# A change to a kernel

A Trainium2 kernel in Tile. Each change is traced through the code before it is run; then its result is given, and at the end why.

## The inputs

From the reference program:

~~~python
D_MODEL = 1024
BATCH = 1
SEQ = 1024
DEPTH = 2
CHUNK = 64
N_META = 16
Q_BLOCK = 128
HEAD_DIM = 64
DIFF_WIDTH = D_MODEL // 2
FOX_WIDTH = D_MODEL - DIFF_WIDTH
DIFF_HEADS = DIFF_WIDTH // (2 * HEAD_DIM)
FOX_HEADS = FOX_WIDTH // HEAD_DIM
ROT_DIM = HEAD_DIM // 4
ROPE_THETA = 500000.0
RMS_EPS = 1e-6
SUBLN_EPS = 1e-5
COL_SIZES = (DIFF_WIDTH, DIFF_WIDTH, DIFF_WIDTH, DIFF_WIDTH,
             FOX_WIDTH, FOX_WIDTH, FOX_WIDTH, FOX_HEADS, FOX_WIDTH)
D_IN = 4 * DIFF_WIDTH + 4 * FOX_WIDTH + FOX_HEADS
kernel_name = "hymba_diff_fox_streaming_trunk"
_drawn_inputs = setup_inputs
def setup_inputs(seed: int = 0) -> dict:
    key = jax.random.key(seed)
    ks = jax.random.split(key, 12)
    f32 = jnp.float32
    return {
        "x": jax.random.normal(ks[0], (BATCH, SEQ, D_MODEL), f32),
        "meta_tokens": jax.random.normal(ks[1], (N_META, D_MODEL), f32),
        "norm_gain": 1.0 + 0.02 * jax.random.normal(ks[2], (DEPTH, D_MODEL), f32),
        "w_in": jax.random.normal(ks[3], (DEPTH, D_MODEL, D_IN), f32) * D_MODEL ** -0.5,
        "forget_bias": 0.1 * jax.random.normal(ks[4], (DEPTH, FOX_HEADS), f32),
        "lambda_q1": 0.1 * jax.random.normal(ks[5], (DEPTH, HEAD_DIM), f32),
        "lambda_k1": 0.1 * jax.random.normal(ks[6], (DEPTH, HEAD_DIM), f32),
        "lambda_q2": 0.1 * jax.random.normal(ks[7], (DEPTH, HEAD_DIM), f32),
        "lambda_k2": 0.1 * jax.random.normal(ks[8], (DEPTH, HEAD_DIM), f32),
        "subln_gain": 1.0 + 0.02 * jax.random.normal(ks[9], (DEPTH, 2 * HEAD_DIM), f32),
        "w_out": jax.random.normal(ks[10], (DEPTH, D_MODEL, D_MODEL), f32) * D_MODEL ** -0.5,
        "final_gain": 1.0 + 0.02 * jax.random.normal(ks[11], (D_MODEL,), f32),
    }
def setup_inputs(seed=0):
    import zlib
    import numpy as np
    out = dict(_drawn_inputs(seed))
    spreads = {}
    factors = {'forget_bias': 4.019, 'subln_gain': 6.388, 'final_gain': 2.829}
    for name, (base, spread) in spreads.items():
        noise = np.random.default_rng([zlib.crc32(name.encode()), seed]).standard_normal(out[name].shape)
        drawn = base * np.exp(spread * noise) if base else spread * noise
        out[name] = __import__('jax').numpy.asarray(drawn.astype(out[name].dtype))
    for name, factor in factors.items():
        out[name] = (out[name] * factor).astype(out[name].dtype)
    return out
~~~

## The kernel

This version passes the check below. Parts that the changes do not touch are left out, as marked.

~~~python
import math
from contextlib import ExitStack
import concourse.bass as bass
import concourse.tile as tile
from concourse import mybir
from concourse._compat import with_exitstack
F32 = mybir.dt.float32
F32R = mybir.dt.float32r
BF16 = mybir.dt.bfloat16
I32 = mybir.dt.int32
AF = mybir.ActivationFunctionType
ALU = mybir.AluOpType
P = 128
D = 1024
KT = D // P
N_META = 16
SEQ = 1024
T = N_META + SEQ
HD = 64
RMS_EPS = 1e-6
SUBLN_EPS = 1e-5
BIG = 1e30
SCALE = HD ** -0.5
BS = [0, 80, 208, 336, 464, 592, 720, 848, 976]
BE = BS[1:] + [T]
NB = 9
CS = [0, 336, 720]
CE = [336, 720, T]
CW = 384
WB, XB, QB, EB, AB, GB, OB, TCB = 8, 4, 8, 6, 2, 3, 3, 3
MW = 512
TB, SB = 2, 3
HIA = [1, 1, 0, 1, 1, 1, 1, 1, 0, 1, 1, 0]
LOP = [1, 1, 1, 1, 1, 1, 0, 0, 0, 1, 1, 0]
ORDER = ("k0 q0 k1 q1 | g0 k2 v1 q2 | g1 k3 q3 | g2 v2 k4 q4 | g3 k5 q5 | g4 v3 h k6 q6 | k7 q7 g5 | "
         "g6 g7")
START = "T0 S0 N0 x2 S1 T1 N1 v v v v v v S2 T2 N2 v v v v v v"
COL, TRAN, TURN = 0.458e-3, 0.109, 0.088
LS, LSC, LT, L1S, LROT, LFOX = ((1.9, 0.0033), (3.4, 0.0042)), 0.7, 2.4, 4.87, 8.0, 5.61
OT1, OT2, OT3, OW, OL = 2.46, 4.57, 2.54, 7.53, 4.52
CMAX, SLACK, RMIN, RMAX, STEP, FR0, FR1 = 3.17, 0.4, 0.03, 2.52, 2, 2, 2
COST = {"k": 11.4, "q": 11.4, "g": 11.4, "v": 25.7, "h": 0.0}
FADD = [0.0, 0.0, 0.0, 0.0, 0.0, 0.0, 0.0, 20.0]
ATT = [26.3] * 4 + [36.0] * 4
DQ, DK, DV, DG, FQ, FK, FV, FF, FG = 0, 512, 1024, 1536, 2048, 2560, 3072, 3584, 3592
C_ID, C_U, C_DM, C_DM0 = 0, 128, 256, 256 + T
C_END = C_DM0 + 80
SHUF = list(range(8, 16)) + list(range(8)) + list(range(16, 32))
def pieces(n):
    k = -(-n // 512)
    w = -(-n // k)
    w += w % 2
    out, a = [], 0
    while a < n:
        b = min(n, a + w)
        out.append((a, b))
        a = b
    return out
@with_exitstack
def trunk_kernel(ctx, tc, x, meta, norm_gain, w_in, fbias, lq1, lk1, lq2, lk2,
                 subln, w_out, fgain, cst, cstb, rope, out):
    nc = tc.nc
    depth = w_in.shape[0]
    cp = ctx.enter_context(tc.tile_pool(name="cp", bufs=1))
    sb = ctx.enter_context(tc.tile_pool(name="sb", bufs=1))
    ps = ctx.enter_context(tc.tile_pool(name="ps", bufs=1, space=bass.MemoryType.PSUM))
    dr = ctx.enter_context(tc.tile_pool(name="dr", bufs=1, space=bass.MemoryType.DRAM))
    dma = nc.sync.dma_start
    ident = cp.tile([P, P], F32, name="ident")
    cb16 = cp.tile([P, 2 * P], BF16, name="cb16")
    identb, trib = cb16[:, 0:P], cb16[:, P:2 * P]
    dm = cp.tile([P, MW], BF16, name="dm")
    dm0 = cp.tile([P, 80], BF16, name="dm0")
    for t, r, a in ((dm, 64, MW - 64), (dm0, N_META, N_META)):
        nc.gpsimd.memset(t, 0.0)
        nc.gpsimd.memset(t[0:r, a:], BIG)
    ng = cp.tile([P, depth, KT], F32, name="ng")
    sg = cp.tile([P, depth], F32, name="sg")
    fb = cp.tile([P, depth, 8], F32, name="fb")
    ones = cp.tile([P, 1], F32, name="ones")
    nc.vector.memset(ones, 1.0)
    zero1 = cp.tile([P, 1], F32, name="zero1")
    nc.vector.memset(zero1, 0.0)
    neglam = cp.tile([P, depth], F32, name="neglam")
    sgs = [cp.tile([P, 1], F32, name=f"sgs{l}") for l in range(depth)]
    fgc = cp.tile([P, KT], F32, name="fgc")
    qls = [[cp.tile([P, CE[c] - CS[c]], F32R, name=f"ql{c}{s}") for s in range(2)]
           for c in range(3)]
    ats = [cp.tile([P, 2 * CW + 192], F32R, name=f"at{i}") for i in range(AB)]
    AH, AL = 128, CW + 192
    dma(out=ident, in_=cst[:, C_ID:C_ID + P])
    for t in ats:
        nc.gpsimd.memset(t[:, 0:AH].bitcast(F32), 0.0)
        nc.gpsimd.memset(t[:, AL - 64:AL].bitcast(F32), 0.0)
    for c in range(3):
        for s in range(2):
            nc.gpsimd.memset(qls[c][s][64 - 64 * s:128 - 64 * s, :].bitcast(F32), 0.0)
    nc.scalar.activation(zero1, zero1, AF.Copy)
    def st(tag, w, dt=F32, bufs=None):
        bufs = bufs or {"tc": TCB}.get(tag, 3)
        return sb.tile([P, w], dt, name=tag, tag=tag, bufs=bufs)
    def big(tag, bufs, dt=F32):
        return sb.tile([P, T], dt, name=tag, tag=tag, bufs=bufs)
    def load_constants():
        dma(out=sg, in_=subln.rearrange("l p -> p l"))
        dma(out=fgc, in_=fgain.rearrange("(k p) -> p k", p=P))
        dma(out=cb16, in_=cstb)
        dma(out=fb, in_=fbias.rearrange("(o l) h -> o l h", o=1).to_broadcast([P, depth, 8]))
        for l in range(depth):
            lam_init = 0.8 - 0.6 * math.exp(-0.3 * l)
            nc.vector.tensor_scalar(sgs[l], sg[:, l:l + 1], 0.5 * (1.0 - lam_init), None, ALU.mult)
            lt = st("tc", CW)
            for i, a in enumerate((lq1, lk1, lq2, lk2)):
                dma(out=lt[:, i * HD:(i + 1) * HD], in_=a[l:l + 1, :].to_broadcast([P, HD]))
# ... lines 115 to 123 left out
    hscr = dr.tile([KT, P, T], F32, name="hscr")
    oscr = dr.tile([depth, 3, KT, P, CW], F32, name="oscr")
    nscr = dr.tile([depth, 4, T], F32, name="nscr")
    cscr = dr.tile([depth, 8, T], F32, name="cscr")
    class Clock:
        t = 0.0
        kind = 0
        evicted = [0.0] * SB
        def add(self, kind, t):
            self.t += t + TURN * (kind != self.kind)
            self.kind = kind
        def scored(self):
            self.evicted = self.evicted[1:] + [max(self.t, self.evicted[-1]) + LSC]
    pe = Clock()
    const = {}
    when = {}
    def mm(o, a, b, start, stop, passes=1):
        n = math.prod(b.shape[1:])
        nc.tensor.matmul(o, a, b, start=start, stop=stop)
        pe.add(b.dtype == BF16, max(n * passes * COL, 0.056))
    def tr(o, a, idn):
        nc.tensor.transpose(o, a, idn)
        pe.add(2, TRAN)
    def drive(steps):
        t0 = pe.t
        for _ in steps:
            if pe.t == t0:
                pe.t += 0.5
            t0 = pe.t
    def rsqrt_small(xs, n, rows):
        i = sb.tile([P, 36], I32, name="rsi", tag="rsi", bufs=1)
        y = sb.tile([P, 36], I32, name="rsy", tag="rsy", bufs=2)
        t = sb.tile([P, 36], F32, name="rst", tag="rst", bufs=1)
# ... lines 157 to 165 left out
    def proj_ps(tag="pj"):
        return ps.tile([P, 512], F32, name=tag, tag=tag, bufs={"pj": 2, "sc": SB, "tp": TB}[tag])
    def att_ps():
        return ps.tile([P, 512], F32, name="tp", tag="tp", bufs=TB)
    def bcast_rows(rs, c):
        pt = proj_ps()
        for b in range(3):
            j = 3 * c + b
            n = BE[j] - BS[j]
            o = BS[j] - CS[c]
            mm(pt[:, o:o + n], rs[:n, b:b + 1].to_broadcast([n, P]), ident[:n, :n], True, True, 4)
        return pt
    def row_sums(srcs, c, scale, eps):
# ... lines 179 to 192 left out
    def load_w(src, k, cols):
        n = sum(b - a for a, b in cols)
        kk = 2 if n == P else 1
        sg_ = sb.tile([P, kk, n], F32, name="wst", tag="wst", bufs=XB)
# ... lines 197 to 201 left out
        hi = sb.tile([P, kk, n], F32R, name="whi", tag="whi", bufs=WB)
        lo = sb.tile([P, kk, n], F32R, name="wlo", tag="wlo", bufs=WB)
# ... lines 204 to 211 left out
    def load_w_all(src, cols):
        out_, k = [], 0
        while k < KT:
            r = load_w(src, k, cols)
            out_ += r
            k += len(r)
        return out_
    def skip(l, c):
        return N_META if l == depth - 1 and c == 0 else 0
    def mtile(ws, act, c, box, o=0):
        w = CE[c] - CS[c]
        while act[c] is None:
            yield True
        hi, lo = act[c]
        pt = proj_ps()
        box.append(pt)
        n = 0
        for k in range(KT):
            wh, wl = ws[k]
            for a, b in ((wh, hi), (wl, hi), (wh, lo)):
                mm(pt[:, o:w], a, b[:, k, o:w], n == 0, n == 3 * KT - 1)
                n += 1
            if k % STEP == STEP - 1 and k < KT - 1:
                yield
    def hc_tiles():
        a = sb.tile([P, 9 * 256], F32, name="hc", tag="v", bufs=3)
        b = sb.tile([P, T], F32, name="hcb", tag="kt", bufs=4)
        return a, b
    def hc_view(hc, c, k):
        w = CE[c] - CS[c]
        a, b = hc
        return a[:, k * w:(k + 1) * w] if k < 6 else b[:, (k - 6) * w:(k - 5) * w]
    def hc_load(hc, c):
        w = CE[c] - CS[c]
        for t_, lo, hi in ((hc[0], 0, 6), (hc[1], 6, 8)):
            dma(out=t_[:, 0:(hi - lo) * w].rearrange("p (k w) -> p k w", w=w),
                in_=hscr[lo:hi, :, CS[c]:CE[c]].rearrange("k p w -> p k w"))
    def hc_store(hc, c):
        w = CE[c] - CS[c]
        for t_, lo, hi in ((hc[0], 0, 6), (hc[1], 6, 8)):
            dma(out=hscr[lo:hi, :, CS[c]:CE[c]].rearrange("k p w -> p k w"),
                in_=t_[:, 0:(hi - lo) * w].rearrange("p (k w) -> p k w", w=w))
    def act_tiles(c):
        w = CE[c] - CS[c]
        hi = sb.tile([P, KT, w], F32R, name=f"acth{c}", tag=f"acth{c}", bufs=1)
        lo = sb.tile([P, KT, w], F32R, name=f"actl{c}", tag=f"actl{c}", bufs=1)
        return hi, lo
    def make_hn(l, c, hc, rs):
        w = CE[c] - CS[c]
        pt = bcast_rows(rs, c)
        rb = st("tc", CW)
        nc.scalar.activation(rb[:, :w], pt[:, :w], AF.Copy)
        hi, lo = act_tiles(c)
        for k in range(KT):
            norm_piece(l, k, hc_view(hc, c, k), rb[:, :w], hi[:, k, :], lo[:, k, :])
        return hi, lo
# ... lines 268 to 295 left out
    def first_turn(c, xts):
# ... lines 297 to 299 left out
        for k in range(KT):
            pt = ps.tile([P, 512], F32, name="sc", tag="sc", bufs=SB)
# ... lines 302 to 307 left out
            nc.scalar.activation(h, pt[:, :w], AF.Copy)
            if not hc:
                dma(out=hscr[k, :, CS[c]:CE[c]], in_=h)
            hs.append(h)
# ... lines 312 to 314 left out
    def first_norm(c, hs, rs):
        w = CE[c] - CS[c]
        pt = bcast_rows(rs, c)
        rb = st("gs", CW, bufs=GB)
        nc.scalar.activation(rb[:, :w], pt[:, :w], AF.Copy)
        hi, lo = act_tiles(c)
        for k in range(KT):
            norm_piece(0, k, hs[k], rb[:, :w], hi[:, k, :], lo[:, k, :])
        return hi, lo
    def norm_piece(l, k, src, rb, hi, lo):
        t = st("tc", CW)
        w = src.shape[-1]
        nc.vector.scalar_tensor_tensor(t[:, :w], src, ng[:, l, k:k + 1], rb, ALU.mult, ALU.mult)
        nc.scalar.activation(hi, t[:, :w], AF.Copy)
        eng = nc.gpsimd if k % 2 else nc.vector
        eng.tensor_tensor(lo, t[:, :w], hi.bitcast(F32), ALU.subtract)
    def rotate(pt, c, scale, o=0):
        a, b = CS[c] + o, CE[c]
        w = b - a
        rt = sb.tile([P, T], F32, name="cb", tag="cb", bufs=2)[:, 0:2 * w]
# ... lines 335 to 345 left out
    def split(hi, lo, src, scale=1.0):
        nc.scalar.activation(hi, src, AF.Copy, scale=scale)
        if scale == 1.0:
            nc.vector.tensor_tensor(lo, src, hi.bitcast(F32), ALU.subtract)
        else:
            nc.vector.scalar_tensor_tensor(lo, src, scale, hi.bitcast(F32), ALU.mult, ALU.subtract)
    def halves(s):
        return slice(64 * s, 64 * s + 64), slice(64 - 64 * s, 128 - 64 * s)
    def k_unit(l, p, acts, box):
        diff = p < 4
        k0 = (DK if diff else FK) + (p % 4) * P
        while box.get("sp", 0) < p - 1:
            yield True
        ws = load_w_all(w_in[l], [(k0, k0 + P)])
        kt = [big("kt", 4, F32R) for _ in range(2)]
        for c in range(3):
# ... lines 362 to 364 left out
            yield from mtile(ws, acts, c, mb)
            src = rotate(mb[0], c, 1.0) if diff else mb[0]
            for s in range(2):
                r, ro = halves(s)
                split(kt[s][r, a:b], kt[s][ro, a:b], src[r, :w])
            box["k", p, c] = kt
            when["k", p, c] = pe.t + (LROT if diff else LFOX)
            yield
    def q_unit(l, p, acts, box):
        diff = p < 4
        q0 = (DQ if diff else FQ) + (p % 4) * P
        ws = load_w_all(w_in[l], [(q0, q0 + P)])
        for c in range(3):
            w = CE[c] - CS[c]
            while p and (p - 1, c) not in box["sc_ok"]:
                yield True
            mb, o = [], skip(l, c)
            yield from mtile(ws, acts, c, mb, o)
            src, scale = (rotate(mb[0], c, -SCALE, o), 1.0) if diff else (mb[0], -SCALE)
            qq = [st("qq", CW, F32R, QB) for _ in range(2)]
            ql = qls[c]
            if o:
                for t in qq + ql:
                    nc.gpsimd.memset(t[:, :o].bitcast(F32), 0.0)
            for s in range(2):
                r, ro = halves(s)
                split(qq[s][r, o:w], ql[s][r, o:w], src[r, o:w], scale)
                nc.gpsimd.tensor_scalar(qq[s][ro, o:w], qq[s][r, o:w].bitcast(F32), 1.0, 1.0,
                                        ALU.mult, ALU.mult)
            box["q", p, c] = (qq, ql)
            when["q", p, c] = pe.t + (LROT if diff else LFOX)
            yield
    def v_unit(l, u, acts, box):
        diff = u < 2
        v0 = (DV if diff else FV) + (u % 2) * 256
        cols = [(v0, v0 + 256)]
        n = 256
        ff = u == 2
        if ff:
            cols.append((FF, FF + 8))
            n = 264
        while u and box.get("vp", 0) < 2 * u - 1:
            yield True
        ws = load_w_all(w_in[l], cols)
        vt = [sb.tile([P, NB, 256], F32R, name="v", tag="v", bufs=3) for _ in range(2)]
        if ff:
            z = st("ffz", NB * 8, bufs=1)
            nc.vector.memset(z, 0.0)
        for j in range(NB):
            c = j // 3
            while acts[c] is None:
                yield True
            hi, lo = acts[c]
            sz = BE[j] - BS[j]
            pad = 64 if j == NB - 1 else 0
            o = BS[j] - CS[c] - pad
            m = sz + pad
            pt = proj_ps()
            i = 0
            for k in range(KT):
                wh, wl = ws[k]
                for a, b in ((hi, wh), (hi, wl), (lo, wh)):
                    mm(pt[:m, :n], a[:, k, o:o + m], b[:, :n], i == 0, i == 3 * KT - 1)
                    i += 1
                if k == 3:
                    yield
            for s in range(2):
                src = pt[pad:m, s * P:(s + 1) * P]
                if pad:
                    nc.gpsimd.memset(vt[s][0:pad, j, :].bitcast(F32), 0.0)
                if diff:
                    vh, vl = vt[s][pad:m, j, 0:P], vt[s][pad:m, j, P:2 * P]
                else:
                    src = src.rearrange("p (h d) -> p h d", h=2)
                    vv = vt[s][pad:m, j, :].rearrange("p (h x d) -> p h x d", h=2, x=2)
                    vh, vl = vv[:, :, 0, :], vv[:, :, 1, :]
                split(vh, vl, src, 1.0 if diff else 0.5)
            if ff:
                nc.vector.tensor_tensor(z[:sz, j * 8:(j + 1) * 8], pt[pad:m, 256:264],
                                        fb[:sz, l, :], ALU.add)
            box["v", 2 * u, j], box["v", 2 * u + 1, j] = vt
            when["v", 2 * u, j] = when["v", 2 * u + 1, j] = pe.t + 2.0
            if ff and j == NB - 1:
                box["lf"] = log_forget(l, z)
            yield
    def log_forget(l, z):
        n = NB * 8
        az = st("tc", CW)[:, :n]
        nc.vector.scalar_tensor_tensor(az, z, -1.0, z, ALU.mult, ALU.max)
        e = st("tc", CW)[:, :n]
        nc.scalar.activation(e, az, AF.Exp, scale=-1.0)
        d = st("tc", CW)[:, :n]
        nc.vector.tensor_scalar(d, e, 2.0, None, ALU.add)
        nc.vector.reciprocal(d, d)
        s = az
        nc.vector.tensor_tensor(s, e, d, ALU.mult)
        w = d
        nc.vector.tensor_tensor(w, s, s, ALU.mult)
        q = e
        nc.vector.tensor_scalar(q, w, 1.0 / 15, None, ALU.mult)
        for i in (13, 11, 9, 7, 5, 3):
            nc.vector.scalar_tensor_tensor(q, q, 1.0 / i, w, ALU.add, ALU.mult)
        nc.vector.scalar_tensor_tensor(q, q, 1.0, s, ALU.add, ALU.mult)
        nc.vector.tensor_scalar(z, z, 0.0, None, ALU.min)
        nc.vector.scalar_tensor_tensor(z, q, -2.0, z, ALU.mult, ALU.add)
        def cumulate():
            crow = big("cb", 2)
            upper = st("tc", CW)
            dma(out=upper[:, 0:P], in_=cst[:, C_U:C_U + P])
            for c in range(3):
                pt = proj_ps("sc")
                for j in range(3 * c, 3 * c + 3):
                    sz = BE[j] - BS[j]
                    o = BS[j] - CS[c]
                    mm(pt[:8, o:o + sz], z[:sz, j * 8:(j + 1) * 8], upper[:sz, :sz], True, True, 4)
                for j in range(3 * c, 3 * c + 3):
                    o = BS[j] - CS[c]
                    sz = BE[j] - BS[j]
                    prev = crow[:8, BS[j] - 1:BS[j]] if j else zero1[:8, :]
                    nc.vector.tensor_scalar(crow[:8, BS[j]:BE[j]], pt[:8, o:o + sz], prev, None,
                                            ALU.add)
            dma(out=cscr[l], in_=crow[:8, :])
        return cumulate
    def gate(l, p, acts, box):
        g0 = (DG if p < 4 else FG) + (p % 4) * P
        ws = load_w_all(w_in[l], [(g0, g0 + P)])
        parts = 1 if p < 4 else 2
        def finished(p, c):
            return sum((p, c, s) in box["fin"] for s in range(parts))
        def load_o(p, c):
            n = finished(p, c)
            if not n:
                return ()
            w = CE[c] - CS[c]
            o = st("ta", CW, F32, OB)
            dma(out=o[0:n * P // parts, :w], in_=oscr[l, c, p, 0:n * P // parts, 0:w])
            return (o,) * n
        for c in range(3):
            w = CE[c] - CS[c]
            while box["kept"] >= (GB - 1 if p == 7 and c else GB):
                yield True
            mb, c0 = [], skip(l, c)
            yield from mtile(ws, acts, c, mb, c0)
            there = load_o(p, c)
            pt = mb[0]
            th = st("tc", CW)
            nc.scalar.activation(th[:, c0:w], pt[:, c0:w], AF.Tanh, scale=0.5)
            keep = len(there) < parts
            g = st("gs", CW, bufs=GB) if keep else th
            nc.vector.scalar_tensor_tensor(g[:, c0:w], th[:, c0:w], 1.0, pt[:, c0:w],
                                           ALU.add, ALU.mult)
            if there:
                o = there[0][0:len(there) * P // parts, c0:w]
                nc.gpsimd.tensor_tensor(o, o, g[0:o.shape[0], c0:w], ALU.mult)
                dma(out=oscr[l, c, p, 0:o.shape[0], c0:w], in_=o)
                box["done"]["g", c] = pe.t + 2.0
            if keep:
                box["kept"] += 1
                box["gs", p, c] = g
            yield
    def scores(kt, q, s, j, ext, bias, tri, l=None):
        pad = 64 if j == NB - 1 else 0
        sz = BE[j] - BS[j]
        m = sz + pad
        c = j // 3
        qq, ql = q
        q = slice(BS[j] - pad - CS[c], BE[j] - CS[c])
        rows = slice(0, m)
        e = big("e", EB)
        mn = st("mn", 4, bufs=6)
        pcs = pieces(ext)
        for i, (a, b) in enumerate(pcs):
            pt = ps.tile([P, 512], F32, name="sc", tag="sc", bufs=SB)
            b2 = max(b, 256) if len(pcs) == 1 else b
            mm(pt[:m, :b2 - a], qq[s][:, q], kt[s][:, a:b2], True, False)
            last = tri and i == len(pcs) - 1
            mm(pt[:m, :b2 - a], ql[s][:, q], kt[s][:, a:b2], False, not last)
            if last:
                mm(pt[:m, BS[j] - a:b - a], identb[:m, :m], trib[:m, pad:pad + sz], False, True)
            pe.scored()
            least = 3e38 if i == 0 else mn[rows, i - 1:i]
            if tri or i == len(pcs) - 1:
                nc.vector.tensor_tensor_reduce(
                    e[rows, a:b], pt[rows, :b - a], bias(a, b)[rows, :], op0=ALU.add, op1=ALU.min,
                    scale=1.0, scalar=least, accum_out=mn[rows, i:i + 1])
            else:
                nc.vector.tensor_scalar(e[rows, a:b], pt[rows, :b - a], 1.0, least, ALU.mult,
                                        ALU.min, accum_out=mn[rows, i:i + 1])
        if l is None:
            l = st("ls", 2, bufs=6)[:, 0:1]
        nc.scalar.activation(e[rows, :ext], e[rows, :ext], AF.Exp, scale=-1.0,
                             bias=mn[rows, len(pcs) - 1:len(pcs)], accum_out=l[rows, :])
        return e, l, rows
    class Unit:
        def __init__(self, l, p, s, c, box):
            self.l, self.p, self.s, self.c, self.box = l, p, s, c, box
            self.w = CE[c] - CS[c]
            self.at = {}
            self.tiles = (6, 8, 7) if c == 2 else range(3 * c, 3 * c + 3)
            self.nblk = 3 * c + 3
            self.diff = p < 4
            self.ev = {}
            self.ready = 0.0
            self.begun = False
        def score_steps(self):
            return [(j, m) for j in self.tiles for m in range(2 if self.diff else 1)]
        def score(self, j, m):
            l, ext = self.l, BE[j]
            if j == self.tiles[-1] and (m if self.diff else self.s):
                self.box["sc_ok"].add((self.p, self.c))
            kt = self.box["k", self.p, self.c]
            q = self.box["q", self.p, self.c]
            if not self.diff:
                cb = self.box["cb", self.s]
                e, l, rows = scores(kt, q, self.s, j, ext, lambda a, b: cb[:, a:b], True)
                r = st("rl", 2, bufs=6)
                nc.vector.reciprocal(r[rows, 0:1], l[rows, :])
                nc.gpsimd.tensor_scalar(e[rows, :ext], e[rows, :ext], r[rows, 0:1], 1.0,
                                        ALU.mult, ALU.mult)
                self.at[j] = e, rows
                self.ready = max(self.ready, pe.t + LS[0][0] + LS[0][1] * ext)
                return
            l0 = self.box["l0"][:, self.p, j:j + 1]
            def bias(a, b):
                return dm0[:, a:b] if j == 0 else dm[:, MW - ext + a:MW - ext + b]
            e, ls, rows = scores(kt, q, m, j, ext, bias, False, l0 if m == 0 else None)
            if m == 0:
                r = st("rl", 2, bufs=6)
                nc.gpsimd.tensor_scalar(r[rows, 0:1], l0[rows, :], neglam[rows, l:l + 1], 1.0,
                                        ALU.mult, ALU.mult)
                self.e0 = e, r
                return
            e0, r = self.e0
            nc.vector.reciprocal(r[rows, 1:2], ls[rows, :])
            nc.vector.tensor_tensor(r[rows, 1:2], r[rows, 1:2], r[rows, 0:1], ALU.mult)
            nc.vector.scalar_tensor_tensor(e0[rows, :ext], e[rows, :ext], r[rows, 1:2],
                                           e0[rows, :ext], ALU.mult, ALU.add)
            self.at[j] = e0, rows
            self.ready = max(self.ready, pe.t + LS[1][0] + LS[1][1] * ext)
        def pad(self, j):
            return 64 if j == NB - 1 else 0
        def groups(self):
            n = self.nblk
            return [(j,) for j in range(n - 2)] + [(n - 2, n - 1)]
        def transp(self, g):
# ... lines 610 to 613 left out
            for i in self.tiles:
                e, rows = self.at[i]
                o = BS[i] - CS[c] - self.pad(i)
                for j in g:
                    if i >= j:
                        oo = o if j == g[0] else w
                        k0 = BS[j] - self.pad(j)
                        tr(tp[:kz, oo:oo + BE[i] - CS[c] - o], e[rows, k0:k0 + kz],
                           ident[rows, rows])
            n1 = w if len(g) == 1 else w + BE[g[1]] - BS[g[1]] + self.pad(g[1])
# ... lines 624 to 628 left out
            ready = pe.t + LT
            if c and g[0] < 3 * c or g[0] == 0:
                self.ev[g[0]] = (n0, ah, al, ready)
            else:
                z = max(256 - (w - n0), 0)
                self.ev[g[0]] = (n0 - z, *(t[:kz, x - z:x + w - n0] for x in (AH, AL)), ready)
            if len(g) == 2:
                two = []
                for x in (AH, AL):
                    v = t[:kz, 0:P]
                    two.append(bass.AP(v.tensor, v.offset,
                                       [list(v.ap[0]), [x + w - n0, 2], [1, P]]))
                self.ev[g[1]] = (w - 256, *two, ready)
        def av(self, j):
            w = self.w
            kz = BE[j] - BS[j] + self.pad(j)
            if j == 0:
                self.po = ps.tile([P, 512], F32, name="po", tag="po", bufs=1)
            n1, ah, al, _ = self.ev.pop(j)
            v = self.box["v", self.p, j]
            if self.diff:
                vh, vl = v[:kz, j, 0:P], v[:kz, j, P:2 * P]
                prods = ((vh, ah), (vl, ah), (vh, al))
            else:
                vs = v[:kz, j, self.s * P:(self.s + 1) * P]
                prods = ((vs, ah), (vs, al))
            o = self.po[:, n1:w]
            if len(ah.shape) == 3:
                o = o.rearrange("p (x w) -> p x w", x=2)
            for n, (a, b) in enumerate(prods):
                mm(o, a, b, j == 0 and n == 0, j == self.nblk - 1 and n == len(prods) - 1)
        def finish(self):
            l, p, c, w, po = self.l, self.p, self.c, self.w, self.po
            g = self.box.get(("gs", p, c))
            o = st("ta", CW, F32, OB)
            late = []
            if self.diff:
                hr = slice(0, P)
                nc.scalar.activation(o[:, :w], po[:, :w], AF.Copy, scale=sgs[l][:, 0:1])
                sq = st("ta", CW, F32, OB)
                nc.scalar.activation(sq[:, :w], po[:, :w], AF.Square)
                late.append((pe.t + L1S, lambda: head_sums(sq, c, p, self.box)))
            else:
                hr = slice(64 * self.s, 64 * self.s + 64)
                lo = st("ta", CW, F32, OB)
                nc.scalar.activation(lo[0:64, :w], po[64:128, :w], AF.Copy)
                nc.vector.tensor_tensor(o[hr, :w], po[0:64, :w], lo[0:64, :w], ALU.add)
            if g is not None:
                c0 = skip(l, c)
                nc.gpsimd.tensor_tensor(o[hr, c0:w], o[hr, c0:w], g[hr, c0:w], ALU.mult)
            dma(out=oscr[l, c, p, hr, 0:w], in_=o[hr, :w])
            self.box["fin"].add((p, c, self.s))
            if self.diff or self.s:
                self.box["kept"] -= g is not None
                self.box["done"][p, c] = pe.t
            return late
    def head_sums(sq, c, p, box):
        box["sums"] += 1
        pt = proj_ps("sc")
        for b in range(3):
            j = 3 * c + b
            a = BE[j] - P - CS[c] if j == NB - 1 else BS[j] - CS[c]
            mm(pt[:, b:b + 1], sq[:, a:a + P], ones, True, True, 4)
        nc.vector.tensor_copy(box["ms"][:, p, 3 * c:3 * c + 3], pt[:, 0:3])
    def attention(l, box):
        units = [Unit(l, p, s, c, box) for p in range(8) for c in range(3)
                 for s in range(1 if p < 4 else 2)]
        def score(u, step):
            if not u.begun:
                u.begun = True
                if u.c == 0 and u.s == 0:
                    box["sp"] = u.p
                    for s in range(0 if u.diff else 2):
                        cb = box["cb", s] = big("cb", 2)
                        h = 2 * (u.p - 4) + s
                        dma(out=cb, in_=cscr[l, h:h + 1, :].to_broadcast([P, T]))
            u.score(*step)
        late = []
        todo = units[0].score_steps()
        yield 0.0, ("k", 0, 0)
        yield 0.0, ("q", 0, 0)
        while todo:
            yield pe.evicted[0], None
            score(units[0], todo.pop(0))
        for i, u in enumerate(units):
            nx = units[i + 1] if i + 1 < len(units) else None
            todo = nx.score_steps() if nx else []
            free = EB - 3
            if nx and nx.diff:
                free = 2 * free - 1
            if nx and nx.p != u.p and not nx.diff:
                free = 0
            gs = u.groups()
            n = len(gs)
            seq = [("t", g) for g in gs[:TB]]
            for i, g in enumerate(gs):
                seq += [("a", j) for j in g]
                if i + TB < n:
                    seq.append(("t", gs[i + TB]))
            nt = 0
            yield u.ready, ("v", u.p, 0)
            box["vp"] = u.p
            for k, (what, j) in enumerate(seq):
                if late and pe.t >= late[0][0]:
                    late.pop(0)[1]()
                    yield 0.0, None
                if what == "t":
                    u.transp(j)
                    nt += 1
                else:
                    yield u.ev[j][3], ("v", u.p, j)
                    u.av(j)
                yield 0.0, None
                if todo and (nt == n or (free > 0 and nt >= FR0 and k % FR1 == FR1 - 1)):
                    free -= 1
                    yield 0.0, ("k", nx.p, nx.c)
                    yield pe.evicted[0], ("q", nx.p, nx.c)
                    score(nx, todo.pop(0))
                    yield 0.0, None
            for t0, f in late:
                yield t0, None
                f()
            late = u.finish()
            while todo:
                yield 0.0, ("k", nx.p, nx.c)
                yield pe.evicted[0], ("q", nx.p, nx.c)
                score(nx, todo.pop(0))
                yield 0.0, None
        for t0, f in late:
            yield t0, None
            f()
    def head_norms(l, box):
        while box["sums"] < 12:
            yield True
        v, l0 = st("msv", 36, bufs=1), box["l0"].rearrange("p h j -> p (h j)")
        nc.vector.scalar_tensor_tensor(v, l0, SUBLN_EPS, l0, ALU.mult, ALU.mult)
        nc.vector.scalar_tensor_tensor(v, box["ms"].rearrange("p h j -> p (h j)"), 1.0 / P, v,
                                       ALU.mult, ALU.add)
        rs = rsqrt_small(v, 36, P)
        def turn():
            pt = proj_ps("sc")
            tr(pt[:36, 0:P], rs, ident)
            rt = st("tc", CW)[:, 0:P]
            nc.scalar.activation(rt[:36, :], pt[:36, 0:P], AF.Copy)
            for h in range(4):
                for j0, j1 in ((0, 1), (1, 8), (8, 9)):
                    n = BE[j0] - BS[j0]
                    dma(out=nscr[l, h, BS[j0]:BE[j1 - 1]].rearrange("(j t) -> j t", t=n),
                        in_=rt[9 * h + j0:9 * h + j1, P - n if j0 == NB - 1 else 0:
                               P if j0 == NB - 1 else n])
        box["lf"] = turn
    def out_load(l, c, t, k0):
        w = CE[c] - CS[c]
        dma(out=t[1].bitcast(F32)[:, k0:k0 + 4, :],
            in_=oscr[l, c, k0:k0 + 4, :, 0:w].rearrange("k p w -> p k w"))
    def out_split(l, c, t, k0):
        w = CE[c] - CS[c]
        hi, lo = t
        of = lo.bitcast(F32)
        for k in range(k0, k0 + 4):
            if k < 4:
                t2 = st("tc", CW)
                dma(out=t2[:, :w], in_=nscr[l, k:k + 1, CS[c]:CE[c]].to_broadcast([P, w]))
                nc.vector.tensor_tensor(t2[:, :w], of[:, k, :], t2[:, :w], ALU.mult)
                split(hi[:, k, :], lo[:, k, :], t2[:, :w])
            else:
                split(hi[:, k, :], lo[:, k, :], of[:, k, :])
    def out_main(l, c, hc, act, box):
        w = CE[c] - CS[c]
        ssq = st("gs", CW, bufs=GB)
        box.append([ssq])
        for n in range(KT):
            ws = load_w_all(w_out[l], [(n * P, (n + 1) * P)])
            mb = []
            o = skip(l, c)
            yield from mtile(ws, {c: act}, c, mb, o)
            pt = mb[0]
            hv = hc_view(hc, c, n)
            nc.vector.tensor_tensor(hv[:, o:], hv[:, o:], pt[:, o:w], ALU.add)
            if l < depth - 1:
                dma(out=hscr[n, :, CS[c]:CE[c]], in_=hv)
            last = l == depth - 1 and c == 2 and n == KT - 1
            if n == 0:
                nc.scalar.activation(ssq[:, :w], hv, AF.Square)
            else:
                sq = st("ta", CW, F32, OB) if last else st("tc", CW)
                nc.scalar.activation(sq[:, :w], hv, AF.Square)
                if last:
                    box[0].append(sq)
                else:
                    nc.gpsimd.tensor_tensor(ssq[:, :w], ssq[:, :w], sq[:, :w], ALU.add)
            if l == depth - 1:
                nc.scalar.activation(hv, hv, AF.Copy, scale=fgc[:, n:n + 1])
            yield
            if last:
                break
            if l == depth - 1 and c == 2 and n == 4:
                box.append(turn_ps(("sc", "sc", "sc")))
                turn_back(hc, c, range(4), box[1])
    def turn_ps(tags):
        return [ps.tile([P, 512], F32, name=t, tag=t, bufs={"sc": SB, "tp": TB, "po": 1}[t])
                for t in tags]
    def turn_back(hc, c, ks, pts):
        for j, pt in zip(range(3 * c, 3 * c + 3), pts):
            sz = BE[j] - BS[j]
            o = BS[j] - CS[c]
            for k in ks:
                tr(pt[:sz, k % 4 * P:(k % 4 + 1) * P], hc_view(hc, c, k)[:, o:o + sz], ident)
    def out_tail(l, c, hc, ob, new):
        t0 = pe.t
        if l < depth - 1:
            while pe.t < t0 + OT1:
                yield
            rs = row_sums(ob[0], c, 1.0 / D, RMS_EPS)
            t0 = pe.t
            while pe.t < t0 + OT2:
                yield
            new[c] = make_hn(l + 1, c, hc, rs)
            return
        if c < 2:
            while pe.t < t0 + 3.0:
                yield
        else:
            two = turn_ps(("tp", "tp", "po"))
            turn_back(hc, c, range(4, 7), two)
        rs = row_sums(ob[0], c, 1.0 / D, RMS_EPS)
        if c == 2:
            turn_back(hc, c, (7,), two)
        t0 = pe.t
        if c < 2:
            while pe.t < t0 + 3.0:
                yield
        for b in range(3):
            j = 3 * c + b
            sz = BE[j] - BS[j]
            o = BS[j] - CS[c]
            r0 = N_META if j == 0 else 0
            ot = big("e", EB)
            for half in range(2):
                if c == 2:
                    pt = (ob[1], two)[half][b]
                else:
                    pt = ps.tile([P, 512], F32, name="sc", tag="sc", bufs=SB)
                    for k in range(4):
                        tr(pt[:sz, k * P:(k + 1) * P],
                           hc_view(hc, c, 4 * half + k)[:, o:o + sz], ident)
                cols = slice(half * 512, (half + 1) * 512)
                if half:
                    nc.vector.tensor_scalar(ot[:sz, cols], pt[:sz, :], rs[:sz, b:b + 1], None,
                                            ALU.mult)
                else:
                    nc.scalar.activation(ot[:sz, cols], pt[:sz, :], AF.Copy, scale=rs[:sz, b:b + 1])
                if c == 2:
                    dma(out=out[0, BS[j] - N_META:BE[j] - N_META, cols], in_=ot[:sz, cols])
            if c < 2:
                dma(out=out[0, BS[j] + r0 - N_META:BE[j] - N_META, :], in_=ot[r0:sz, 0:D])
                t0 = pe.t
                while pe.t < t0 + OT3:
                    yield
    def weave(main, side):
        for _ in main:
            next(side, None)
            yield
    def fills(l, acts, box, new):
        unit = {"k": k_unit, "q": q_unit, "g": gate, "v": v_unit}
        todo = ORDER.replace("|", "").split()
        other = None
        while todo:
            u = todo.pop(0)
            now = head_norms(l, box) if u == "h" else unit[u[0]](l, int(u[1]), acts, box)
            for r in now:
                if r and other is None:
                    g = next((x for x in todo if x[0] == "g"), None)
                    if g and u[0] != "v":
                        todo.remove(g)
                        other = gate(l, int(g[1]), acts, box)
                if r and other is not None:
                    r = next(other, "end")
                    if r == "end":
                        other, r = None, True
                yield r
            if "lf" in box and u[0] not in "vh":
                box.pop("lf")()
            if other is not None and (not todo or todo[0][0] == "v"):
                yield from other
                other = None
        ts, hcs = [], []
        for c in range(3):
            hcs.append(hc_tiles())
            hc_load(hcs[c], c)
            ts.append(act_tiles(c))
            out_load(l, c, ts[c], 0)
            t0 = pe.t
            while pe.t < t0 + OL and (7, 2) not in box["done"]:
                yield True
            out_split(l, c, ts[c], 0)
            if c == 1:
                break
        tail = iter(())
        for c in range(3):
            while (7, c) not in box["done"]:
                yield True
            out_load(l, c, ts[c], 4)
            out_split(l, c, ts[c], 4)
            t0 = max(box["done"][7, c], box["done"].get(("g", c), 0.0))
            while pe.t < t0 + OW and (7, 2) not in box["done"]:
                yield True
            ob = []
            yield from weave(out_main(l, c, hcs[c], ts[c], ob), tail)
            drive(tail)
            tail = out_tail(l, c, hcs[c], ob, new)
            if c == 0:
                hcs.append(hc_tiles())
                hc_load(hcs[2], 2)
                ts.append(act_tiles(2))
                out_load(l, 2, ts[2], 0)
                out_split(l, 2, ts[2], 0)
        box["tail"] = tail
    def layer(l, acts, box, new):
        for n in ("ms", "l0"):
            box[n] = sb.tile([P, 4, NB], F32, name=n, tag=n, bufs=1)
            nc.vector.memset(box[n], 1.0)
        fill = fills(l, acts, box, new)
        credit, t0 = 0.0, pe.t
        fdone = adone = 0.0
        fcost = [sum(COST[u[0]] for u in part.split()) + x for part, x in zip(ORDER.split("|"), FADD)]
        for need, key in attention(l, box):
            adone += pe.t - t0
            p = box.get("sp", 0)
            left = sum(fcost[:p + 1]) - fdone, sum(ATT[:p + 1]) - adone
            ratio = min(max(left[0] / max(left[1], 1.0), RMIN), RMAX)
            credit += ratio * (pe.t - t0)
            while key is not None and key not in box:
                t1 = pe.t
                assert next(fill, "end") is None, key
                credit -= pe.t - t1
                fdone += pe.t - t1
            need = max(need, when.get(key, 0.0))
            credit = max(credit, -CMAX)
            while credit > 0 or pe.t < need - SLACK:
                t1 = pe.t
                if next(fill, "end") is not None:
                    credit = min(credit, 0.0)
                    break
                credit -= pe.t - t1
                fdone += pe.t - t1
            pe.t = max(pe.t, need)
            t0 = pe.t
        when.clear()
        drive(fill)
    with tc.manual_schedule(engines={mybir.EngineType.PE}):
        acts = [None] * 3
        box = {"done": {}, "sc_ok": set(), "fin": set(), "kept": 0, "sums": 0, "at": 0}
        v0 = v_unit(0, 0, acts, box)
        xs = [first_load(0)]
        next(v0)
# ... lines 985 to 987 left out
        for op in START.split():
            c = int(op[1:] or 0)
            if op[0] == "v":
                next(v0)
# ... lines 992 to 1010 left out
_INS = ["x", "meta_tokens", "norm_gain", "w_in", "forget_bias", "lambda_q1", "lambda_k1",
# ... lines 1012 to 1036 left out
def kernel(**inputs):
# ... lines 1038 to 1046 left out
    for name, a in host.items():
        arrays[f"in_{name}_dram"] = a
        args.append(nc.dram_tensor(f"in_{name}_dram", a.shape, _mybir.dt.from_np(a.dtype),
                                   kind="ExternalInput").ap())
    args.append(nc.dram_tensor("out_0_dram", (1, SEQ, D), _mybir.dt.float32,
                               kind="ExternalOutput").ap())
    with _tile.TileContext(nc, schedule_with_timeline_sim=True) as tc:
        trunk_kernel(tc, *args)
    r = _run(nc, [arrays], core_ids=[0])
    return r.results[0]["out_0_dram"]
~~~

## The check

Each version is built for the chip and then run in the instruction-level simulator with its race detector on. The run must end, and the outputs must be finite and agree with the reference within bounds. A version can fail by a data race, a semaphore race, a deadlock, NaN or inf, wrong values, a read of memory that it has not written, or a refusal by the build. The simulator fills memory that was never written with NaN and refuses most reads of bytes that still belong to an earlier tile. Tile gives a tile its slot at its first write; tiles of one tag take their slots in the order in which the code first writes them, while other ready work may be reordered; a deadlock over slots is found when the kernel is built.

## Change 1, to the kernel above

~~~diff
--- before.py
+++ after.py
@@ -32,8 +32,8 @@
 TB, SB = 2, 3
 HIA = [1, 1, 0, 1, 1, 1, 1, 1, 0, 1, 1, 0]
 LOP = [1, 1, 1, 1, 1, 1, 0, 0, 0, 1, 1, 0]
-ORDER = ("k0 q0 k1 q1 | g0 k2 v1 q2 | g1 k3 q3 | g2 v2 k4 q4 | g3 k5 q5 | g4 v3 h k6 q6 | k7 q7 g5 | "
-         "g6 g7")
+ORDER = ("k0 q0 k1 q1 | k2 q2 v1 g0 | k3 q3 g1 | k4 v2 q4 g2 | k5 q5 g3 | k6 q6 v3 h g4 | "
+         "k7 q7 g5 | g6 g7")
 START = "T0 S0 N0 x2 S1 T1 N1 v v v v v v S2 T2 N2 v v v v v v"
 COL, TRAN, TURN = 0.458e-3, 0.109, 0.088
 LS, LSC, LT, L1S, LROT, LFOX = ((1.9, 0.0033), (3.4, 0.0042)), 0.7, 2.4, 4.87, 8.0, 5.61
@@ -703,6 +703,9 @@
                         h = 2 * (u.p - 4) + s
                         dma(out=cb, in_=cscr[l, h:h + 1, :].to_broadcast([P, T]))
             u.score(*step)
+        def there(u):
+            return all(x in box and when.get(x, 0.0) <= pe.t + SLACK
+                       for x in (("k", u.p, u.c), ("q", u.p, u.c)))
         late = []
         todo = units[0].score_steps()
         yield 0.0, ("k", 0, 0)
@@ -725,7 +728,7 @@
                 seq += [("a", j) for j in g]
                 if i + TB < n:
                     seq.append(("t", gs[i + TB]))
-            nt = 0
+            nt = due = 0
             yield u.ready, ("v", u.p, 0)
             box["vp"] = u.p
             for k, (what, j) in enumerate(seq):
@@ -739,10 +742,11 @@
                     yield u.ev[j][3], ("v", u.p, j)
                     u.av(j)
                 yield 0.0, None
-                if todo and (nt == n or (free > 0 and nt >= FR0 and k % FR1 == FR1 - 1)):
+                due += nt >= FR0 and k % FR1 == FR1 - 1
+                if todo and (nt == n or (free > 0 and due > 0)) and there(nx):
                     free -= 1
-                    yield 0.0, ("k", nx.p, nx.c)
-                    yield pe.evicted[0], ("q", nx.p, nx.c)
+                    due -= 1
+                    yield pe.evicted[0], None
                     score(nx, todo.pop(0))
                     yield 0.0, None
             for t0, f in late:
~~~

### Trace

1. The hunks in order.
   - `ORDER` is re-sequenced: each `k`/`q` pair comes before the gate of its part. `v1`, `v3` follow `q2`, `q6`; `v2` now sits between `k4` and `q4`. Touches tags kt, v, whi/wlo, pj, gs, cb and the deferred `box["lf"]`.
   - A new closure `there(u)` reads `box` and `when`.
   - `nt = due = 0`.
   - The early-score condition uses a stored count `due` and `there(nx)`. The two forcing yields become `yield pe.evicted[0], None`. Touches sc banks, tag e, kt, qq, ql.

2. Names. `due += nt >= FR0 and k % FR1 == FR1 - 1` adds one Boolean. `there(nx)` is reached only if `todo` is non-empty, hence `nx` is not None. The keys have the form stored by `box["k", p, c]` and `box["q", p, c]`. A score inside the loop therefore never reads a missing key. Leftover steps use the untouched `while todo:` block, which still forces both keys.

3. Slots of e. Can stored `due` let more scores run ahead? `free > 0` still bounds them: `2 * (EB - 3) - 1` = 9 for diff, 5 for fox, 0 where the next unit starts a fox head. A diff unit has 6 steps and leaves three live tiles plus one short-lived, beside three of the current unit: 7 of 8. Fox: 3 + at most 5 = 8. `nt == n` means that all transposes of the current unit are already issued. Earlier bursts do not raise these totals.

4. kt, 4 slots, two per head pair. `while box.get("sp", 0) < p - 1` holds k2 until (1,0) is begun. All head-0 scores are then in the PE order, so k2's tiles wait only on earlier PE work. ql has one tile per c and half; `while p and (p - 1, c) not in box["sc_ok"]` precedes its rewrite. Position in `ORDER` changes neither guard.

5. Can the build loop for ever on `while key is not None and key not in box`?
   - Scoring (2,0) needs k2, q2 c0: sp = 1 and (1,0) is scored.
   - AV of (2,0) needs v1, now behind all of q2. q2 c2 needs (1,2) scored, done before (1,2)'s own AV; v1 needs `vp` >= 1, set by then.
   - Scoring (4,0) needs q4 c0 behind v2: `2 * u - 1` = 3, and `box["vp"] = 3` was set at (3,0).
   - AV of (6,0) needs v3 behind q6: (5,2) is scored and vp >= 5.
   - Then `h` needs 12 sums. The twelfth comes with the late work of (3,2), run within unit (4,0).
   Each demand is met by fill whose guard is already open.

6. Gates. Can a gate stuck on `box["kept"] >= GB` block a demanded unit? Gates are pulled in order by `next((x for x in todo if x[0] == "g"), None)`. When g0 is reached after v1 it is the first gate, kept = 0. A pulled gate is drained before a v unit; when v1 is demanded, heads 0 and 1 have finished and given back their gs tiles, and g2 alone keeps at most three. Sticking needs two further gates pulled far ahead, which the credit ratio (down to `RMIN`) discourages.

7. Weights. A k, q or g unit takes four whi tiles of `WB` = 8, a v unit eight. `todo[0][0] == "v"` drains the other gate before a v unit, and none starts while `u[0]` is "v". At most main 4 + gate 4. pj has two slots for the same two streams. The left-out part of `load_w` is not relied on.

8. The deferred `lf`. v2 stores `cumulate`, which writes `cscr`. It runs at `if "lf" in box and u[0] not in "vh"`. Formerly the next unit was k4, so `cscr` was written before q4 c0 existed. Now the next unit is q4, so it runs only when all three chunks of q4 are issued and the fill is stepped once more. The reader is `dma(out=cb, in_=cscr[l, h:h + 1, :]...)` at the first score of (4,0), which needs only q4 c0. Could that read come first, onto bytes never written? No guard forbids it; the emission clock decides.

9. The clock around head 3, by count.
   - Attention for one diff head pair: scores (624 + 1776 + 2864 columns) x 4 x 0.458e-3 = 9.6, plus 0.3 for the 256 minimum; transposes 45 x 0.109 = 4.9; AV 5648 x 3 x 0.458e-3 = 7.8; head sums 0.5; turns about 2.6. The sum is near 26, which agrees with `ATT` 26.3.
   - Part 3 is now `k4 v2 q4 g2`: 11.4 + 25.7 + 11.4 + 11.4 = 59.9. Ratio against 26.3 is 2.28, under `RMAX` 2.52.
   - sp = 3 is set early in (2,2), roughly 8 units of attention time before its end. g1's rest and part of k4 fill that span. From (3,0)'s AV, about 24 remain, with about 54 of fill left: ratio near 2.2.
   - The rest of k4 and v2 (about 31) end near 14; q4 ends near 19 to 20.
   - q4 c2 needs (3,2) scored, due by the end of (3,1), near 16 or 17. That is about when c2 is reached; a blocked step takes g2 instead.

10. When is (4,0) first scored? For nx = (4,0), `nx.p != u.p and not nx.diff` sets `free = 0`, so only `nt == n` allows it. In (3,2) there are 8 groups and the last transpose is issued after a5, leaving a6, a7 and a8: near 23 of the 24. So `cumulate` leads the read by about 3 units of attention time, roughly the g2 that stands after q4. Ready-time waits add fill.

11. The thin case. If q4 were late, the forced yield of q4 c0 carries `when` = pe.t + 5.61. Fill would then run c1 (384 x 24 x 0.458e-3 = 4.2) but not all of c2 (3.5), and the read would precede `cumulate`. That requires the fill to lag by more than about 7; the ratio is recomputed at every yield from `left`, which works against such a lag. Layer 1 has the same counts apart from `skip`'s 16 columns. Unseen lines shift the clock only outside the span around head 3.

12. After `cumulate`, crow takes one cb slot and the two cb tiles follow. q3's rotates are earlier, so two slots suffice; the `cscr` write and read are ordered by Tile as accesses of one DRAM tile. The Trainium skill's DMA page says queue order does not order such DMAs, so that tracked wait is what counts.

13. The other `lf`, `turn`, now runs after g4, or after k7 if g4 was pulled. Its reader is `out_split`, with k < 4, after the whole list; a non-v unit always follows h. `rs` stays in rsy, whose other users are row sums outside this span.

14. Weighing. Guards, slots and demands close on printed lines. The riskiest access is the cb load from `cscr`, now ordered after `cumulate` by the credit clock and `free = 0` rather than by a key. The count puts the write first by several units, so a pass is forecast; an unwritten `cscr` read is the leading alternative.

Verdict before the run: it passes the check (chance of passing: 69 in 100).

### Result

The version deadlocked.

~~~text
DeadlockException: Deadlock detected!
Tile ms_10660 (needed by I-10661, InstMemset from kernel.py::954) is waiting for a slot of tag 'ms' (without tag= or offset=, a tile's tag is its name) of pool 'sb' (bufs=1); all of that tag's slots are held by ms_815.
Tile rsv_10380 (needed by I-10381, InstMemset from kernel.py::187) is waiting for a slot of tag 'rsv' (without tag= or offset=, a tile's tag is its name) of pool 'sb' (bufs=2); all of that tag's slots are held by rsv_9344, rsv_9847.
Tile whi_5386 (needed by I-5388, InstActivation from kernel.py::206) is waiting for a slot of tag 'whi' (without tag= or offset=, a tile's tag is its name) of pool 'sb' (bufs=8); all of that tag's slots are held by whi_4792, whi_4798, whi_4804, whi_4810, whi_5074, whi_5080, whi_5086, whi_5092.
Tile cb_4765 (needed by I-4772, InstTensorScalarPtr from kernel.py::484) is waiting for a slot of tag 'cb' (without tag= or offset=, a tile's tag is its name) of pool 'sb' (bufs=2); all of that tag's slots are held by cb_4696, cb_4698.
Tile wst_5629 (needed by I-5630, InstDMACopy from kernel.py::199) is waiting for a slot of tag 'wst' (without tag= or offset=, a tile's tag is its name) of pool 'sb' (bufs=4); all of that tag's slots are held by wst_5384, wst_5390, wst_5396, wst_5402.
Tile sc_4840 (needed by I-4841, InstMatmult from kernel.py::142) is waiting for a slot of tag 'sc' (without tag= or offset=, a tile's tag is its name) of pool 'ps' (bufs=3); all of that tag's slots are held by sc_4768, sc_4775, sc_4782.
If the tiles on a line above must be live at the same time, raise bufs= for their tag or give some of them another tag.
  line 1057, in kernel: with _tile.TileContext(nc, schedule_with_timeline_sim=True) as tc:
~~~

## Trying a fix

Steps 8 and 11 found it: the read preceded `cumulate`. `cb_4696` and `cb_4698` are head 4's loads; `cb_4765` is `crow`, whose three undrained inputs are `sc_4768`, `sc_4775`, `sc_4782`. Moving `v2` before `k4` orders `cumulate` by key.

~~~diff
--- before.py
+++ after.py
@@ -33,5 +33,5 @@
 HIA = [1, 1, 0, 1, 1, 1, 1, 1, 0, 1, 1, 0]
 LOP = [1, 1, 1, 1, 1, 1, 0, 0, 0, 1, 1, 0]
-ORDER = ("k0 q0 k1 q1 | k2 q2 v1 g0 | k3 q3 g1 | k4 v2 q4 g2 | k5 q5 g3 | k6 q6 v3 h g4 | "
+ORDER = ("k0 q0 k1 q1 | k2 q2 v1 g0 | k3 q3 g1 | v2 k4 q4 g2 | k5 q5 g3 | k6 q6 v3 h g4 | "
          "k7 q7 g5 | g6 g7")
 START = "T0 S0 N0 x2 S1 T1 N1 v v v v v v S2 T2 N2 v v v v v v"
~~~

`cumulate` now runs when `k4` ends, before `q4` can store its first key, and (4,0) cannot be scored without that key. `crow` therefore takes its slot before either `cb` load in both layers. `v2` needs only `vp` at 3, set before (4,0) is demanded. The new risk is a changed emission clock: a gate pulled earlier must drain before `v2`, but heads 2 and 3 have finished by the forced demand. A second hidden fault remains possible. Chance of passing: 83 in 100.

The patched version passed the check.

The run confirms that the patched `ORDER` clears the deadlock and bounds in the simulator; the patched version was not run on a chip. It also shows that the gate drain before `v2`, which the forecast weighed, stops nothing in this order. The patch cures the fault: a key, no longer the clock, puts `cumulate` ahead of the head-4 loads. It gives up the place of `v2` between `k4` and `q4`; the rest of the change stays.

## Why change 1 failed

A deferred writer must be emitted before its readers, or they read what it has not written. Where both share a tag and the readers, emitted first, hold every slot, the build also stops if their release needs anything that waits on the writer. `big("cb", 2)` serves both sides here, and the scores that would release the loads need sc banks which `cumulate` fills. Before the change, `v2 k4 q4` ran `cumulate` after k4, before any q4 key existed.

On a chip. The build stops while the instructions are being ordered, so no program exists and nothing reaches a chip.

The trace in hindsight. Step 8 asked the right question and wrote that "No guard forbids it", but steps 9 to 11 then closed it with an estimate of the clock. The assumption was that q4 would be complete about 3 units of time before the first score of (4,0). Nothing printed requires that: the first chunk of q4 already stores the key that the score demands, and the three chunks are separate yields. A margin of that size in a sum of rounded costs cannot stand in for a key.

Step 8 feared an unwritten read, and step 11 saw how the order could turn; neither carried it to the slots. Step 12 assumed its order too: "crow takes one cb slot and the two cb tiles follow". Taking the reverse order there, with the three `proj_ps("sc")` of `cumulate`, gives the cycle. Step 14 named an unwritten `cscr` read as the alternative, though the slot cycle stops the build first. Its statement that slots "close on printed lines" was false for cb, whose two slots suffice only in the order that the clock was trusted to give.

Step 3 counts with the wrong constant: `EB` is 6, not 8, so `free` is 5 for a diff unit and 3 for a fox unit, not 9 and 5. Five early diff steps, or the three steps of a fox unit, leave at most three tiles live beside three of the current unit, so its conclusion still holds, at six of six slots.

A small slip in step 9: the 256 minimum adds 224 columns, times 4 and 0.458e-3, about 0.41, not 0.3.

To carry over. When a re-sequenced fill order moves a deferred producer behind a unit whose first chunk already releases the consumer, look for a key that orders the two; if only an emission clock does, try the reverse order against the bytes that the consumer reads and against every `bufs` count that both sides share.
